# A change to a kernel

A Trainium2 kernel in raw Bass. Each change is traced through the code before it is run; then its result is given, and at the end why.

## The inputs

From the reference program:

~~~python
D_MODEL = 1024
BATCH = 1
SEQ = 256
DEPTH = 2
CHUNK = 64
HG_HEADS = 4
HG_DK = 128
HG_W = HG_HEADS * HG_DK
RET_HEADS = 4
RET_DK = 128
RET_DV = 256
RET_QK = RET_HEADS * RET_DK
RET_V = RET_HEADS * RET_DV
ML_HEADS = 4
ML_DK = 128
ML_DV = 256
ML_QK = ML_HEADS * ML_DK
ML_V = ML_HEADS * ML_DV
CONV_W = 4
D_FF = 4 * D_MODEL
EPS = 1e-6
GATE_CAP = 15.0
ROPE_BASE = 10000.0
N_EVEN = (DEPTH + 1) // 2
N_ODD = DEPTH // 2
EVEN_IN = 4 * HG_W + 2 * RET_QK + 2 * RET_V
EVEN_OUT = HG_W + RET_V
ODD_IN = 2 * ML_QK + 2 * ML_V + 2 * ML_HEADS
DEPTH_2 = 1
N_HEADS_ATTN = 8
HEAD_DIM = 64
ATTN_WIDTH = N_HEADS_ATTN * HEAD_DIM
MOBA_BLOCK = 256
MOBA_TOPK = 3
Q_CHUNK = 32
ROPE_THETA = 500000.0
ROT_DIM = HEAD_DIM // 4
CONV_WIDTH = 512
CONV_K = 3
N_BRANCH = 2
IN_COLS = 3 * ATTN_WIDTH + 3 * CONV_WIDTH + N_BRANCH * D_MODEL
N_GROUPS = 4
EXPERTS_PER_GROUP = 8
N_EXPERTS = N_GROUPS * EXPERTS_PER_GROUP
TOPK_IN_GROUP = 2
D_EXPERT = 512
MOE_BLOCK = 128
N_MOD = 6
def setup_inputs(seed=0):
    out = dict(first_inputs(seed))
    for name, value in second_inputs(seed + 1).items():
        if name != "x":
            out[name + "_2"] = value
    return out
def setup_inputs(seed=0):
    import zlib
    import numpy as np
    out = dict(_drawn_inputs(seed))
    spreads = {}
    factors = {'hg_lower_bound': 2.865,
     'od_conv_b': 6.742,
     'b_ada_2': 5.265,
     'g_norm1_2': 8.0,
     'g_norm2_2': 35.877,
     'g_q_2': 64.0,
     'g_k_2': 64.0,
     'conv_b_2': 64.0,
     'b_rg_2': 64.0,
     'b_re_2': 64.0,
     'w_pa_2': 3.709}
    for name, (base, spread) in spreads.items():
        noise = np.random.default_rng([zlib.crc32(name.encode()), seed]).standard_normal(out[name].shape)
        drawn = base * np.exp(spread * noise) if base else spread * noise
        out[name] = __import__('jax').numpy.asarray(drawn.astype(out[name].dtype))
    for name, factor in factors.items():
        out[name] = (out[name] * factor).astype(out[name].dtype)
    return out
~~~

## The kernel

This version passes the check below. Parts that the changes do not touch are left out, as marked.

~~~python
from contextlib import ExitStack
import numpy as np
import concourse.bass as bass
from concourse import mybir
F32 = mybir.dt.float32
ALU = mybir.AluOpType
ACT = mybir.ActivationFunctionType
AX = mybir.AxisListType
P = 128
T = 256
TT = T // P
D = 1024
KT = D // P
# ... lines 14 to 25 left out
BW = 4096
# ... lines 27 to 31 left out
B_EV_IN = 0
B_EV_OUT = B_EV_IN + EV_IN
B_MLP0 = B_EV_OUT + EV_OUT
B_OD_IN = B_MLP0 + MLP_B
B_OD_OUT = B_OD_IN + OD_IN
B_MLP1 = B_OD_OUT + OD_OUT
B_IN2 = B_MLP1 + MLP_B
B_PA = B_IN2 + 8
B_PB = B_IN2 + 10
B_IN2_AT = [B_IN2 + b for b in (0, 1, 2, 3, 4, 5, 6, 7, 9, 11)]
B_WO = B_IN2 + IN2 + PA + PB
B_MOE = B_WO + WO
ADA = 6
C_ID = 0
C_TRI = C_ID + P
C_CAU = C_TRI + P
C_NEG = C_CAU + P
C_SEL = C_NEG + 3 * P
C_CS2 = C_SEL + 4 * P
C_FIRST = C_CS2 + 4 * 8
C_ONE = C_FIRST + 8
C_PLACE = C_ONE + P
C_STEP = C_PLACE + 64
C_KEEP = C_STEP + 8
M_LEV = 0
M_DEC = M_LEV + 8 * P
M_CS = M_DEC + 4 * 3 * P
M_END = M_CS + 4 * 64
R_G = 0
R_CW = 32
R_CB = 64
R_G1, R_G2 = 72, 80
R_CW2 = 88
R_CB2 = 100
R_C = 104
R_END = 112
PROJ_BLOCKS = ([B_EV_IN + b for b in range(EV_IN)] + [B_OD_IN + b for b in range(OD_IN)]
               + B_IN2_AT)
SEVEN = ([B_EV_IN + b for b in (1, 2, 3, 8, 9)] + [B_OD_IN + b for b in (1, 2, 3, 5)]
         + B_IN2_AT[1:])
SUM_BUFS = ((0, 2, 3), (3, 0, 2), (2, 3, 0))
MIX_EV = [(6, 0, 1536, 0), (7, 1, 1536, 0), (4, 0, 4096, 4), (5, 0, 4608, 8), (6, 1, 4096, 4), (7, 1, 4608, 8)]
MIX_OD = [(4, 0, 2048, 0), (6, 1, 2048, 0), (5, 0, 2560, 4), (7, 1, 2560, 4)]
Y_BLOCKS = [B_EV_OUT + EV_OUT - 1, B_OD_OUT + OD_OUT - 1]
NGRP = FF // NB
AR_END = 14592
CAP = 32
GRP = 4
QUADS = NE // GRP
QB = 3 * GRP
MOE_BLOCKS = QUADS * QB
MOE_SLOTS = (10, 6, 7, 3, 1, 9, 5, 4, 2, 0, 8)
# ... lines 84 to 94 stand in the diff
    i = np.arange(P)
    s, t = i[:, None], i[None, :]
    keep = np.zeros((P, C_KEEP), np.float32)
    keep[:, C_ID:C_ID + P] = s == t
    keep[:, C_TRI:C_TRI + P] = (s <= t) & (s // CH == t // CH)
    keep[:, C_CAU:C_CAU + P] = s <= t
    neg = np.where(t > s, -BIG, 0.0)
    keep[:, C_NEG:C_NEG + P] = neg
    keep[:, C_NEG + 2 * P:C_NEG + 3 * P] = neg
    for h in range(4):
        keep[h, C_SEL + h * P:C_SEL + (h + 1) * P] = 1.0
    pos = np.arange(T, dtype=np.float32)
    half = 8
    inv = (500000.0 ** (-np.arange(0, 2 * half, 2, dtype=np.float32) / np.float32(2 * half))).astype(np.float32)
    ang = (pos[:, None] * inv[None, :]).astype(np.float32)
    for tt in range(TT):
        keep[:, C_CS2 + tt * 8:C_CS2 + tt * 8 + 8] = np.cos(ang[tt * P:(tt + 1) * P])
        keep[:, C_CS2 + 16 + tt * 8:C_CS2 + 16 + tt * 8 + 8] = np.sin(ang[tt * P:(tt + 1) * P])
    keep[:, C_FIRST:C_FIRST + 8] = np.arange(8, 0, -1)
    keep[:, C_ONE:C_ONE + P] = 1.0
    keep[:, C_PLACE:C_PLACE + 64] = np.arange(1, 65)
    keep[:, C_STEP:C_STEP + T // CAP] = np.arange(T // CAP) * CAP + 0.5
    mix = np.zeros((P, M_END), np.float32)
    mix[:, M_LEV:M_LEV + P] = s == t
    for n in range(7):
        m = 1 << n
        mix[:, M_LEV + (n + 1) * P:M_LEV + (n + 2) * P] = (
            (s // (2 * m) == t // (2 * m)) & (s // m % 2 == 0) & (t // m % 2 == 1))
    for h in range(4):
        lg = np.log1p(-np.exp2(-5.0 - h))
        at = M_DEC + h * 3 * P
        diag = np.where(s <= t, np.exp(lg * (t - s)), 0.0)
        mix[:, at:at + P] = diag
        mix[:, at + P:at + 2 * P] = np.exp(lg * (t + P - s))
        mix[:, at + 2 * P:at + 3 * P] = diag
    inv = (10000.0 ** (-np.arange(64, dtype=np.float32) / np.float32(64))).astype(np.float32)
    ang = (pos[:, None] * inv[None, :]).astype(np.float32)
    for tt in range(TT):
        mix[:, M_CS + tt * 64:M_CS + tt * 64 + 64] = np.cos(ang[tt * P:(tt + 1) * P])
        mix[:, M_CS + 128 + tt * 64:M_CS + 128 + tt * 64 + 64] = np.sin(ang[tt * P:(tt + 1) * P])
    return keep, mix
def block_program(nc, A, out):
    ctx = ExitStack()
    with ctx:
        sems = {}
        def sem(name):
            if name not in sems:
                sems[name] = ctx.enter_context(nc.semaphore(name))
            return sems[name]
        def sb(name, *shape):
            return ctx.enter_context(nc.sbuf_tensor(name, list(shape), F32))
        def sb_i(name, *shape):
            return ctx.enter_context(nc.sbuf_tensor(name, list(shape), mybir.dt.int32))
        X = sb("x_rows", P, TT, D)
        XH = sb("normalised", P, TT * D + KT * T)
        XN = XH[:, 0:TT * D].rearrange("p (t n) -> p t n", t=TT)
        HT = XH[:, TT * D:TT * D + KT * T].rearrange("p (k t) -> p k t", k=KT)
        PR = sb("proj_rows", P, TT, 10 * NB)
        W = sb("weights", P, WSLOTS, BW)
        AR = sb("arena", P, AR_END)
        W10 = sb("early_weights", P, BW)
# ... lines 156 to 159 left out
        MC = sb("mod_cols", P, 4, KT)
        GM = sb("gain_cols", P, 2, KT)
# ... lines 162 to 164 left out
        WR = sb("router_weights", P, KT, NG + NE)
        WG = sb("gate_weights", P, KT, 8)
        G4 = sb("gate_bias", 4, 4)
        PS = ctx.enter_context(nc.psum_tensor("PS", [P, 8, NB], F32))
# ... lines 169 to 177 left out
        K1 = 1024
# ... lines 179 to 216 left out
        AW = PRF[:, 6 * K1:10 * K1].rearrange("p (k n) -> p k n", k=KT)
# ... lines 218 to 245 left out
        LT = PRF[0:NG + NE, 2 * BW + D + 640:2 * BW + D + 640 + T]
        XG = X[:, 0, :].rearrange("p (k t) -> p k t", k=KT)
# ... lines 248 to 250 left out
        SEL1 = GA[:, 0, NB + T:D].rearrange("p (t e c) -> p t e c", t=TT, e=GRP)
        SELW = HN[:, 512:768].rearrange("p (t e c) -> p t e c", t=TT, e=GRP)
        YSB = PRF[:, 2 * BW:2 * BW + D]
# ... lines 254 to 261 left out
        def moe_slot(j):
            s = moe_block_slot(j)
            if s < WSLOTS:
                return W[:, s, :]
            if s < WSLOTS + 2:
                return PRF[:, (s - WSLOTS) * BW:(s - WSLOTS + 1) * BW]
            if s == WSLOTS + 4:
                return XH[:, 0:BW]
            if s == WSLOTS + 6:
                return W10[:, :]
            if s == WSLOTS + 5:
                return AR[:, 2 * K1:2 * K1 + BW]
            at = AR_END - (WSLOTS + 4 - s) * BW
            return AR[:, at:at + BW]
# ... lines 276 to 280 left out
        def fulls(b):
            return 16 * (b // SLOTS + 1)
        def n_type(w, at):
            return w[:, bass.ds(at, NB)].rearrange("(k p) n -> p k n", p=P)
        def k_type(w, at):
            return w[bass.ds(at, NB), :].rearrange("(k p) n -> p k n", p=P)
        def wn(s):
            return W[:, s, :].rearrange("p (k n) -> p k n", k=KT)
        def wk(s):
            return W[:, s, :].rearrange("p (k n) -> p k n", k=4)
        ROW_LOADS = [(R_G + 8 * (2 * l + i), 0, A["norm_g"][l, 2 * i].rearrange("(k p) -> k p", p=P))
                     for l in range(2) for i in range(2)]
        ROW_LOADS += [
            (R_CW, 0, A["od_conv_w"][0].rearrange("j (k p) -> (j k) p", p=P)),
            (R_CB, 0, A["od_conv_b"].rearrange("a (k p) -> (a k) p", p=P)),
            (R_G1, 0, A["g_norm1_2"].rearrange("a (k p) -> (a k) p", p=P)),
            (R_G2, 0, A["g_norm2_2"].rearrange("a (k p) -> (a k) p", p=P)),
            (R_CW2, 0, A["conv_w_2"][0].rearrange("j (k p) -> (j k) p", p=P)),
            (R_CB2, 0, A["conv_b_2"].rearrange("a (k p) -> (a k) p", p=P)),
            (R_C, 0, A["c_2"].rearrange("a (k p) -> (a k) p", p=P)),
            (0, P, A["b_ada_2"].rearrange("a (k p) -> (a k) p", p=P)),
        ]
        def row_loads(queue, loads):
            for at, col, src in loads:
                queue.dma_start(ROWS[at:at + src.shape[0], col:col + P], src).then_inc(sem("rows_in"), 16)
        def small_loads(ld):
            ld("head_in", HN[:, 0:128], A["ev_hg_norm_g"][0].partition_broadcast(P))
            ld("head_in", HN[:, 128:384], A["ev_ret_norm_g"][0].partition_broadcast(P))
            ld("head_in", HN[:, 384:640], A["od_ml_norm_g"][0].partition_broadcast(P))
            ld("head_in", HN[:, 640:704], A["g_q_2"][0].partition_broadcast(P))
            ld("head_in", HN[:, 704:768], A["g_k_2"][0].partition_broadcast(P))
            ld("router_in", RB[:, 0:NG], A["b_rg_2"][0].partition_broadcast(P))
            ld("router_in", RB[:, NG:NG + NE], A["b_re_2"][0].partition_broadcast(P))
            ld("router_in", WR[:, :, 0:NG], A["w_rg_2"][0].rearrange("(k p) n -> p k n", p=P))
            ld("router_in", WR[:, :, NG:NG + NE], A["w_re_2"][0].rearrange("(k p) n -> p k n", p=P))
            ld("gate_in", WG[:, :, :], A["od_w_in"][0, :, 6 * NB:6 * NB + 8].rearrange("(k p) n -> p k n", p=P))
            for g in range(2):
                ld("gate_in", G4[:, g:g + 1], A["od_gate_b"][0, g].rearrange("(h a) -> h a", a=1))
        block = ctx.enter_context(nc.Block())
        @block.sync
        def _(sp):
            def load(b, src):
                s = slot_of(b)
                if b >= SLOTS:
                    sp.wait_ge(sem("block_used"), b - SLOTS + 1)
                sp.dma_start(W[:, s, :].rearrange("p (k n) -> p k n", n=src.shape[2]), src)\
                  .then_inc(sem(f"slot{s}_full"), 16)
            xv = A["x"][0].rearrange("(t p) n -> p t n", p=P)
            sp.dma_start(IDN, A["keep"][:, 0:P]).then_inc(sem("const_in"), 16)
            for tt in range(TT):
                sp.dma_start(X[:, tt, :], xv[:, tt, :]).then_inc(sem(f"x{tt}_in"), 16)
            def ld(name, dst, src):
                sp.dma_start(dst, src).then_inc(sem(name), 16)
# ... lines 334 to 344 stand in the diff
                if b == 0:
                    ld("lb_in", LB, A["hg_lower_bound"].partition_broadcast(P))
                elif b == 2:
                    row_loads(nc.sync, ROW_LOADS[1:])
                    ld("mix_in", MX, A["mix"])
                    ld("mix_in", CK[:, P:C_KEEP], A["keep"][:, P:C_KEEP])
                elif b == 3:
                    small_loads(ld)
            for b in range(EV_OUT):
                load(B_EV_OUT + b, k_type(A["ev_w_out"][0], b * NB))
            def mlp_loads(l, base):
                w1, w2 = A["mlp_w1"][l], A["mlp_w2"][l]
                for b in range(MLP_B):
                    if b < NGRP:
                        load(base + b, n_type(w1, b * NB))
                    else:
                        load(base + b, k_type(w2, (b - NGRP) * NB))
                    if l == 0 and b == 2:
                        ld("ga_in", GA[:, 0, :], A["b_ada_2"][0, 2 * D:3 * D].partition_broadcast(P))
                        ld("ga_in", GA[:, 1, :], A["b_ada_2"][0, 5 * D:6 * D].partition_broadcast(P))
                    if 3 <= b < 3 + ADA:
                        j = ADA * l + b - 3
                        sp.wait_ge(sem("ada_free"), j + 1)
                        sp.dma_start(AW, n_type(A["w_ada_2"][0], j * NB)).then_inc(sem("ada_full"), 16)
            mlp_loads(0, B_MLP0)
            for b in range(OD_IN):
                load(B_OD_IN + b, n_type(A["od_w_in"][0], b * NB))
            for b in range(OD_OUT):
                load(B_OD_OUT + b, k_type(A["od_w_out"][0], b * NB))
            mlp_loads(1, B_MLP1)
            expert_load(0)
            for b in range(8):
                load(B_IN2_AT[b], n_type(A["w_in_2"][0], b * NB))
            load(B_PA, k_type(A["w_pa_2"][0], 0))
            load(B_IN2_AT[8], n_type(A["w_in_2"][0], 8 * NB))
            load(B_PB, k_type(A["w_pb_2"][0], 0))
            load(B_IN2_AT[9], n_type(A["w_in_2"][0], 9 * NB))
            for b in range(WO):
                load(B_WO + b, k_type(A["w_o_2"][0], b * NB))
            def slot_free(j, before):
                sp.wait_ge(sem("block_used"), before + (B_MOE + (j - NSLOT) // GRP * GRP + GRP))
            def last_load(x, half):
                e, at = NE - GRP + x, slice(half * NB, (half + 1) * NB)
# ... lines 388 to 397 stand in the diff
                    last_load(x, 0)
                for x in range(GRP):
                    last_load(x, 1)
            sp.wait_ge(sem("block_used"), B_PB + 1)
            expert_load(1)
            expert_load(2)
            sp.wait_ge(sem("block_used"), B_IN2_AT[9] + 1)
            expert_load(3)
            expert_load(4)
            sp.wait_ge(sem("part_sum"), len(SEVEN))
            expert_load(5)
            sp.wait_ge(sem("merged"), 2)
            expert_load(6)
            sp.wait_ge(sem("mg_T"), 3)
            expert_load(7)
            for c in range(2):
                sp.wait_ge(sem("block_used"), B_WO + c + 1)
# ... lines 415 to 426 stand in the diff
                for tt in range(TT):
                    sp.wait_ge(sem(f"x_final{tt}"), half + 1)
                    sp.dma_start(out_v[:, tt, at], X[:, tt, at]).then_inc(sem("out_stored"), 16)
            sp.wait_ge(sem("out_stored"), 64)
        @block.gpsimd
        def _(pool):
            powers = [0]
            def power(a, b, n, name, count):
                powers[0] += 1
                pool.wait_ge(sem(name), count)
                nc.gpsimd.tensor_scalar(ST[:, a:b], ST[:, a:b], 1.0 / n, EPS, ALU.mult, ALU.add)\
                    .then_inc(sem("mean_ready"), 1)
                pool.wait_ge(sem("mean_ready"), powers[0])
                nc.gpsimd.tensor_tensor(ST[:, a:b], ST[:, a:b], ST[:, 192:192 + b - a], ALU.pow)\
                    .then_inc(sem("rstd_ready"), 1)
            def mean_power(at, other, name, count):
                powers[0] += 1
                pool.wait_ge(sem(name), count)
                more = EPS if other is None else ST[:, other:other + 1]
                nc.gpsimd.tensor_scalar(ST[:, at:at + 1], ST[:, at:at + 1], more, 0.0 if other is None else EPS,
                                        ALU.add, ALU.add).then_inc(sem("mean_ready"), 1)
                pool.wait_ge(sem("mean_ready"), powers[0])
                nc.gpsimd.tensor_tensor(ST[:, at:at + 1], ST[:, at:at + 1], ST[:, 192:193], ALU.pow)\
                    .then_inc(sem("rstd_ready"), 1)
            def norm_powers(n):
                mean_power(0, None, "x_sq", 3 * n + 1)
                mean_power(1, 4, "x_sq", 3 * n + 3)
            def y_powers(r):
                mean_power(2, None, "y_sq", 3 * r + 1)
                mean_power(3, 5, "y_sq", 3 * r + 3)
            def gains(r, name, count):
                pool.wait_ge(sem(name), count)
                nc.gpsimd.dma_start(GB, A["norm_g"][r // 2, 1 + 2 * (r % 2)].partition_broadcast(P))\
                    .then_inc(sem("gain_in"), 16)
            nc.gpsimd.memset(ST[:, 192:224], -0.5).then_inc(sem("half_ready"), 1)
            pool.wait_ge(sem("half_ready"), 1)
            norm_powers(0)
            pool.wait_ge(sem("hg_kT"), 2)
            pool.wait_ge(sem("mix_in"), 32)
            for n in range(8):
                pool.wait_ge(sem("hg_exp"), n + 1)
                if n >= 2:
                    pool.wait_ge(sem("hg_prod"), n)
                nc.gpsimd.tensor_tensor(KS[n % 2], KTT, EX[n % 2].rearrange("p (a b) -> p a b", a=4),
                                        ALU.mult).then_inc(sem("hg_ks"), 1)
            pool.wait_ge(sem("proj_taken"), 6)
            x = PR[:, :, 2048:3072].rearrange("p t (h x d) -> p t h x d", x=2, d=64)
            r = RR.rearrange("p t (h x d) -> p t h x d", x=2, d=64)
            t1 = PR[:, 1, 0:512].rearrange("p (h d) -> p h d", h=8)
            t2 = PR[:, 1, 512:1024].rearrange("p (h d) -> p h d", h=8)
            steps = [0]
            def rope_step(out_, in0, in1, op):
# ... lines 479 to 512 left out
        def _(pe):
# ... lines 514 to 535 left out
            def proj_block(b, norm=None):
                s, n = slot_of(b), proj_n[0]
                pe.wait_ge(sem(f"slot{s}_full"), fulls(b))
                if n >= 2:
                    pe.wait_ge(sem("proj_taken"), n - 1)
                for tt in range(TT):
# ... lines 542 to 546 left out
                    for k in range(KT):
                        last = mm(PS[:, 2 * (n % 2) + tt, :], HT[:, k, tt * P:(tt + 1) * P], wn(s)[:, k, :],
                                  start=(k == 0), stop=(k == KT - 1))
                last.then_inc(sem("block_used"), 1)
                proj_n[0] += 1
            def seven_block(b):
# ... lines 553 to 559 left out
                def product(at, lhs, rhs, first):
                    for k in range(4):
                        last = mm(at, lhs[:, k, :], rhs[:, k, :], start=(first and k == 0), stop=(k == 3),
                                  skip_group_check=not first)
                    return last
                pe.wait_ge(sem(f"slot{s}_full"), fulls(b))
# ... lines 566 to 591 left out
            def out_block(b, lhs, k0, first, last_k, bank=0, mark=True, tile1=()):
                s = slot_of(b)
                pe.wait_ge(sem(f"slot{s}_full"), fulls(b))
                def step(tt, kk, n):
                    return mm(PS[:, bank + 2 * tt + n, :], lhs[:, k0 + kk, tt * P:(tt + 1) * P],
                              wk(s)[:, kk, n * NB:(n + 1) * NB],
                              start=(first and kk == 0), stop=(last_k and kk == 3))
# ... lines 599 to 712 left out
            def values(col, n, dens=None, tile0=None):
                pe.wait_ge(sem("score_p"), 4 * n)
                for tt in range(TT):
                    for h in range(4):
                        v = slice(col + h * RV_D, col + (h + 1) * RV_D)
# ... lines 718 to 736 left out
            def mlp(l, base, norm):
                keep_warm(7, 5)
                transpose_stream(norm)
                for g in range(NGRP):
                    b, h = base + g, g % 2
                    s = slot_of(b)
                    pe.wait_ge(sem(f"slot{s}_full"), fulls(b))
                    if g >= 2:
                        pe.wait_ge(sem("hid_relu"), 2 * (NGRP * l + g - 1))
                    for j in range(4):
                        for k in range(KT):
                            if g == 0 and j == 0 and k % 4 == 0:
                                pe.wait_ge(sem("hT_ready"), 4 * norm + 3 + k // 4)
                            last = mm(PS[:, 4 + 2 * h + j // 2, (j % 2) * T:(j % 2 + 1) * T],
                                      wn(s)[:, k, j * P:(j + 1) * P], HT[:, k, :],
                                      start=(k == 0), stop=(k == KT - 1))
# ... lines 753 to 762 left out
                top, low = slice(0, P), slice(P, T)
                for g in range(NGRP):
                    b, e = base + NGRP + g, g % 2
                    w = wk(slot_of(b))
                    pe.wait_ge(sem(f"slot{slot_of(b)}_full"), fulls(b))
# ... lines 768 to 787 left out
            for g in range(2):
                for k in range(KT):
                    last = mm(PS[0:4, 7, g * T:(g + 1) * T], WG[:, k, 4 * g:4 * g + 4], HT[:, k, :],
                              start=(k == 0), stop=(k == KT - 1))
# ... lines 792 to 838 left out
            def logits(h):
                pr = slice(64 * (h % 2), 64 * (h % 2) + 64)
# ... lines 841 to 858 left out
            for tt in range(TT):
                for h in range(AH):
                    o = PS[:, 6 + tt, h * AD:(h + 1) * AD]
                    v = slice(1024 + h * AD, 1024 + (h + 1) * AD)
# ... lines 863 to 893 left out
            open_rows(0)
            keep_warm(7, 2)
            transpose_stream(5, 1)
            pe.wait_ge(sem("router_in"), 64)
            for tt in range(TT):
                for k in range(KT):
                    if k == 0:
                        pe.wait_ge(sem("hT_ready"), 16 + TT + tt + 1)
                    elif k == 4:
                        pe.wait_ge(sem("hT_high"), TT + tt + 1)
                    last = mm(PS[0:NG + NE, 4 + tt, 0:P], WR[:, k, :], HT[:, k, tt * P:(tt + 1) * P],
                              start=(k == 0), stop=(k == KT - 1))
                last.then_inc(sem("router_raw"), 1)
            quad(6, [HT[:, j, 0:P] for j in range(4)]).then_inc(sem("h2_raw"), 1)
            pe.wait_ge(sem("router_taken"), 2)
            for tt in range(TT):
                last = nc.tensor.transpose(PS[:, 4, tt * 64:tt * 64 + NG + NE], LT[:, tt * P:(tt + 1) * P],
                                           IDN[0:NG + NE, 0:NG + NE])
            last.then_inc(sem("router_raw"), 1)
            quad(7, [HT[:, 4 + j, 0:P] for j in range(4)]).then_inc(sem("h2_raw"), 1)
            for half in range(2):
                pe.wait_ge(sem("h2_rows"), half + 1)
                quad(6 + half, [HT[:, 4 * half + j, P:T] for j in range(4)]).then_inc(sem("h2_raw"), 1)
            pe.wait_ge(sem("x_new"), 15)
            open_rows(1)
            pe.wait_ge(sem("router_taken"), TT + 1)
            keep_warm(5, 1)
            pe.wait_ge(sem("chosen"), 1)
            mm(PS[:, 4, 0:NE], CK[:, C_CAU:C_CAU + P], SEL[:, 0, :], start=True, stop=True)
            mm(PS[:, 4, NE:2 * NE], ONE, SEL[:, 0, :], start=True, stop=False)
            mm(PS[:, 4, NE:2 * NE], CK[:, C_CAU:C_CAU + P], SEL[:, 1, :], start=False, stop=True)
            mm(PS[:, 4, 64:64 + NE], ONE, SEL[:, 0, :], start=True, stop=False)
            mm(PS[:, 4, 64:64 + NE], ONE, SEL[:, 1, :], start=False, stop=True).then_inc(sem("places_raw"), 1)
            pe.wait_ge(sem("h2_rows"), 4)
            def gather():
                for dt in range(KT):
                    for tt in range(TT):
                        last = mm(PS[:, 6 + dt // 4, (dt % 4) * P:(dt % 4 + 1) * P], H2R[:, tt, dt * P:(dt + 1) * P],
                                  SEL1[:, tt, :, :], start=(tt == 0), stop=(tt == TT - 1))
                    if dt % 4 == 3:
                        last.then_inc(sem("ex_gather"), 1)
            def scatter(half, last_quad=False):
                for tt in range(TT):
                    last = mm(PS[:, 2 * tt + half, :], SWT[:, tt * P:(tt + 1) * P], YSB[:, half * NB:(half + 1) * NB],
                              start=False, stop=last_quad, skip_group_check=True)
                    if last_quad:
                        last.then_inc(sem(f"moe_half{half}"), 1)
            def quad_of_experts(q, r):
                n = r * QUADS + q
                last_quad = q == QUADS - 1
                def arrived(kind):
                    for x in range(GRP):
# ... lines 946 to 963 stand in the diff
                    pe.wait_ge(sem("ex_y1"), n)
                    for half in range(2):
                        scatter(half)
                pe.wait_ge(sem("ex_hid"), n + 1)
                for j in range(4):
                    last = nc.tensor.transpose(PS[:, 4, j * P:(j + 1) * P], HIDR[:, j * P:(j + 1) * P], IDN)
                last.then_inc(sem("ex_T"), 1)
                pe.wait_ge(sem("ex_weights"), n + 1)
                for tt in range(TT):
                    last = nc.tensor.transpose(PS[:, 5, tt * P:(tt + 1) * P],
                                               SELW[:, tt, :, :].rearrange("p e c -> p (e c)"), IDN)
                last.then_inc(sem("ex_swT_raw"), 1)
                if not last_quad:
                    pe.wait_ge(sem("ex_places"), n + 2)
                    gather()
                pe.wait_ge(sem("ex_hT"), n + 1)
                if not last_quad:
                    arrived(2)
                for half in range(2):
                    if last_quad:
                        if half:
                            pe.wait_ge(sem("ex_swT"), n + 1)
                            pe.wait_ge(sem("ex_y0"), n + 1)
                            scatter(0, True)
                            keep_warm(4, 1)
                        pe.wait_ge(sem(f"last{half}_full"), r * (16 * GRP) + 16 * GRP)
                    else:
                        pe.wait_ge(sem(("ex_xg0", "ex_xg1")[half]), n + 2)
                    for kk in range(4):
                        for x in range(GRP):
                            w = moe_slot(q * QB + 2 * GRP + x).rearrange("p (k n) -> p k n", k=4)
                            last = mm(PS[CAP * x:CAP * (x + 1), 6 + half, :], HIDT[:, kk, CAP * x:CAP * (x + 1)],
                                      w[:, kk, half * NB:(half + 1) * NB], start=(kk == 0), stop=(kk == 3),
                                      tile_position=(0, CAP * x))
                    if half == 0:
                        last.then_inc(sem("ex_y_raw"), 1)
                last.then_inc(sem("block_used"), GRP)
            def expert_round(r):
                pe.wait_ge(sem("ex_places"), r * QUADS + 1)
                gather()
                for q in range(QUADS):
                    quad_of_experts(q, r)
                pe.wait_ge(sem("ex_y1"), r * QUADS + QUADS)
                scatter(1, True)
            expert_round(0)
            n_rounds = rounds(pe)
            with pe.If(n_rounds > 1):
                with pe.Fori(1, n_rounds) as r:
                    expert_round(r)
        @block.scalar
        def _(act):
            a = nc.scalar.activation
# ... lines 1016 to 1021 left out
            def evac(cols, func, scale=1.0):
                n = n_proj[0]
                act.wait_ge(sem("block_used"), PROJ_BLOCKS[n] + 1)
                src = PS[:, 2 * (n % 2):2 * (n % 2) + 2, :]
                a(PR[:, :, cols:cols + NB], src, func, scale=scale).then_inc(sem("proj_taken"), 1)
                n_proj[0] += 1
                act.wait_ge(sem("proj_taken"), n + 1)
            def part(b, i):
# ... lines 1030 to 1032 left out
                src = PS[:, bank + 1, T:NB] if i == 1 else PS[:, bank, 0:T]
                act.wait_ge(sem("proj_part"), 5 * m + i + 1)
                a(part_rows(b)[:, at:at + T], src, ACT.Copy).then_inc(sem("part_read"), 1)
# ... lines 1036 to 1050 left out
            LEFT, RIGHT = slice(0, NB), slice(NB, D)
            PIECES = ((0, slice(0, D), 0), (1, LEFT, 1), (1, RIGHT, 4))
# ... lines 1053 to 1109 left out
            def squares(src, dst, wait, v, name):
                act.wait_ge(sem(wait), v)
                a(dst, src, ACT.Square).then_inc(sem(name), 1)
# ... lines 1113 to 1120 left out
            def shifted_norm(n):
                for tt in range(TT):
                    act.wait_ge(sem("xT_ready"), 4 * n + 2 * tt + 2)
                    for k in range(4, KT):
# ... lines 1125 to 1171 left out
            def mlp_square(l):
                for i, (tt, at, to) in enumerate(((0, slice(0, D), 2), (1, RIGHT, 5), (1, LEFT, 3))):
# ... lines 1174 to 1211 left out
            def head_squares(tt):
                act.wait_ge(sem("ml_o"), tt + 1)
                for h in range(4):
                    at = slice(h * RV_D, (h + 1) * RV_D)
# ... lines 1216 to 1302 left out
            for q in range(4):
                tt, half = q // 2, q % 2
                act.wait_ge(sem("h2_raw"), q + 1)
                a(H2R[:, tt, :].rearrange("t (k p) -> t p k", k=KT)[:, half * 64:(half + 1) * 64, :],
                  PS[:, 6 + half, :].rearrange("t (p k) -> t p k", k=KT), ACT.Copy).then_inc(sem("h2_rows"), 1)
# ... lines 1308 to 1314 left out
            def quad_of_experts(n, last_quad):
                act.wait_ge(sem("block_used"), n * QB + (B_MOE + GRP))
# ... lines 1317 to 1336 left out
        def _(dve):
# ... lines 1338 to 1341 left out
                ins.then_inc(sem("dve_step"), 1)
                dve.wait_ge(sem("dve_step"), chain[0])
# ... lines 1344 to 1351 left out
            def norm(gain, shift=None):
# ... lines 1353 to 1359 left out
                for q in range(4):
                    tt, half = q // 2, q % 2
                    dst = HT[:, 4 * half:4 * half + 4, tt * P:(tt + 1) * P]
                    src = PS[:, 4 + q, :].rearrange("p (k t) -> p k t", k=4)
                    if shift is None:
                        dve.wait_ge(sem("xT_ready"), 4 * n + q + 1)
                        v.tensor_tensor(dst, src, colb(gain[:, 4 * half:4 * half + 4], P), ALU.mult)\
                            .then_inc(sem("hT_ready"), 1)
                    elif half == 0:
                        dve.wait_ge(sem("xT_ready"), 4 * n + q + 1)
                        for j in range(4):
                            k = 4 * half + j
                            last = v.tensor_scalar(dst[:, j, :], src[:, j, :], gain[:, k:k + 1], shift[:, k:k + 1],
# ... lines 1373 to 1375 left out
            def residual(r):
                LEFT, RIGHT = slice(0, NB), slice(NB, D)
# ... lines 1378 to 1385 left out
                scaled(0, slice(0, D), 1)
                rstd()
                added(0, slice(0, D), 1)
                first, second = (RIGHT, LEFT) if r % 2 else (LEFT, RIGHT)
                scaled(1, first, 2)
# ... lines 1391 to 1407 left out
            def col_sums(b):
# ... lines 1409 to 1412 left out
                dve.wait_ge(sem(f"slot{s}_full"), fulls(b))
# ... lines 1414 to 1442 left out
            def head_norm(src, sq, groups, width, g, gate, tmp, name, value, gate_at=None):
                v.tensor_reduce(ST[:, 16:16 + groups], sq, AX.X, ALU.add).then_inc(sem("sums_ready"), 1)
                rstd()
                link(v.tensor_tensor(tmp, src, colb(ST[:, 16:16 + groups], width), ALU.mult))
# ... lines 1447 to 1513 left out
            def masked(n):
                dve.wait_ge(sem("hg_prod"), n + 1)
                bank = 4 + 2 * (n % 2)
                src = PS[:, bank:bank + 2, :].rearrange("p b (h t) -> p (b h) t", h=4)
                mask = midb(MX[:, M_LEV + n * P:M_LEV + (n + 1) * P], 8)
                if n == 0:
                    tell(v.tensor_tensor(SC, src, mask, ALU.mult), "hg_masked", 1)
                else:
                    t = TMP.rearrange("p (g t) -> p g t", g=8)
                    link(v.tensor_tensor(t, src, mask, ALU.mult))
# ... lines 1524 to 1563 left out
            def hidden_sums(l, g):
# ... lines 1565 to 1567 left out
                at = slice(2 * g, 2 * g + 2)
# ... lines 1569 to 1572 left out
            def weight_sums(l, base, g):
# ... lines 1574 to 1577 left out
                dve.wait_ge(sem(f"slot{s}_full"), fulls(b))
# ... lines 1579 to 1584 left out
            def ada_sums(j):
# ... lines 1586 to 1588 left out
                for k in range(1, KT):
                    step = v.scalar_tensor_tensor(acc, AW[:, k, :], CS[:, k:k + 1], acc, ALU.mult, ALU.add)
                    if k < KT - 1:
# ... lines 1592 to 1752 left out
            for h in range(AH):
# ... lines 1754 to 1756 left out
                if h % 4 == 3:
                    hs = slice(h - 3, h + 1)
# ... lines 1759 to 1813 left out
                    y = PS[:, 2 * tt:2 * tt + 2, :].rearrange("p a b -> p (a b)")[:, at]
                    link(v.tensor_tensor(XN[:, tt, at], y, GA[:, 0, at], ALU.mult))
                    tell(v.tensor_tensor(X[:, tt, at], X[:, tt, at], XN[:, tt, at], ALU.add), "x_new", 13 + i)
            gated_residual(((0, slice(0, D), "y_done", 5), (1, slice(0, NB), "y_done", 6),
                            (1, slice(NB, D), "block_used", B_WO + WO)))
            norm(GM[:, 1, :], MC[:, 2, :])
            for tt in range(TT):
                dve.wait_ge(sem("router_raw"), tt + 1)
                v.tensor_copy(LT[:, tt * P:(tt + 1) * P], PS[0:NG + NE, 4 + tt, 0:P]).then_inc(sem("router_taken"), 1)
            dve.wait_ge(sem("router_raw"), TT + 1)
            scratch = PRF[:, 2 * BW + D:2 * BW + 2 * D]
            L = scratch[:, 0:TT * (NG + NE)].rearrange("p (t n) -> p t n", t=TT)
            link(v.tensor_tensor(L, PS[:, 4, 0:128].rearrange("p (t n) -> p t n", t=2)[:, :, 0:NG + NE],
                                 midb(RB[:, :], TT), ALU.add))
            dve.sem_inc(sem("router_taken"), 1)
            gl = L[:, :, 0:NG]
            el = L[:, :, NG:NG + NE].rearrange("p t (g e) -> p t g e", g=NG)
            def st(at, a, b, c=1):
                at += 128
                flat = scratch[:, at:at + a * b * c]
                if c == 1:
                    return flat.rearrange("p (a b) -> p a b", a=a)
                return flat.rearrange("p (a b c) -> p a b c", a=a, b=b)
            def first_max(x, width, mx, hot):
                link(v.tensor_reduce(mx, x, AX.X, ALU.max))
                link(v.tensor_tensor(hot, x, colb(mx, width), ALU.is_equal))
                link(v.tensor_tensor(hot, hot, midb(CK[:, C_FIRST:C_FIRST + width], TT), ALU.mult))
                link(v.tensor_reduce(ST[:, 140:142], hot, AX.X, ALU.max))
                link(v.tensor_tensor(hot, hot, colb(ST[:, 140:142], width), ALU.is_equal))
            hg = st(0, TT, NG)
            first_max(gl, NG, ST[:, 64:66], hg)
            tell(v.tensor_tensor(ST[:, 72:80].rearrange("p (t g) -> p t g", t=TT), gl, colb(ST[:, 64:66], NG),
                                 ALU.subtract), "r_rows", 1)
            sel = st(64, TT, EG, NG)
            for tt in range(TT):
                link(v.tensor_tensor(sel[:, tt, :, :], el[:, tt, :, :].rearrange("p g e -> p e g"),
                                     midb(hg[:, tt, :], EG), ALU.mult))
            le = st(192, TT, EG)
            link(v.tensor_reduce(le, sel, AX.X, ALU.add))
            h1, h2 = st(256, TT, EG), st(320, TT, EG)
            first_max(le, EG, ST[:, 66:68], h1)
            link(v.scalar_tensor_tensor(le, h1, -BIG, le, ALU.mult, ALU.add))
            first_max(le, EG, ST[:, 68:70], h2)
            tell(v.tensor_tensor(ST[:, 96:98], ST[:, 68:70], ST[:, 66:68], ALU.subtract), "r_rows", 2)
            link(v.tensor_tensor(st(384, TT, EG), h1, h2, ALU.add))
            for tt in range(TT):
                link(v.tensor_tensor(SEL[:, tt, :].rearrange("p (g e) -> p g e", g=NG), colb(hg[:, tt, :], EG),
                                     midb(st(384, TT, EG)[:, tt, :], NG), ALU.mult))
            dve.sem_inc(sem("chosen"), 1)
            PLACE = CK[:, C_PLACE:C_PLACE + CAP].unsqueeze(1).unsqueeze(1).to_broadcast([P, TT, GRP, CAP])
            def of_quad(table, i):
                return table[:, :, bass.ds(i * GRP, GRP)].unsqueeze(3).to_broadcast([P, TT, GRP, CAP])
            def places(i):
                v.tensor_tensor(SEL1, PLACE, of_quad(RK, i), ALU.is_equal).then_inc(sem("ex_places"), 1)
            dve.wait_ge(sem("places_raw"), 1)
            link(v.tensor_tensor(RK, PS[:, 4, 0:2 * NE].rearrange("p (t e) -> p t e", t=TT), SEL, ALU.mult))
            link(v.tensor_reduce(ST[:, 0:1], PS[:, 4, 64:64 + NE], AX.X, ALU.max))
            places(0)
            link(v.tensor_scalar(ST[:, 4:12], CK[:, C_STEP:C_STEP + T // CAP], ST[:, 0:1], None, ALU.is_lt))
            link(v.tensor_reduce(ST[:, 1:2], ST[:, 4:12], AX.X, ALU.add))
            link(v.tensor_copy(RNDS[:, :], ST[:, 1:2]))
            dve.sem_inc(sem("rounds"), 1)
            dve.wait_ge(sem("r_exp"), 2)
            link(v.tensor_reduce(ST[:, 100:102], ST[:, 80:88].rearrange("p (t g) -> p t g", t=TT), AX.X, ALU.add))
            link(v.tensor_scalar(ST[:, 102:104], ST[:, 98:100], 1.0, None, ALU.add))
            link(v.tensor_tensor(ST[:, 102:104], ST[:, 102:104], ST[:, 100:102], ALU.mult))
            link(v.reciprocal(ST[:, 102:104], ST[:, 102:104]))
            link(v.tensor_tensor(ST[:, 98:100], ST[:, 98:100], ST[:, 102:104], ALU.mult))
            link(v.tensor_tensor(h1, h1, colb(ST[:, 102:104], EG), ALU.mult))
            link(v.tensor_tensor(h2, h2, colb(ST[:, 98:100], EG), ALU.mult))
            link(v.tensor_tensor(h1, h1, h2, ALU.add))
            for tt in range(TT):
                link(v.tensor_tensor(CWC[:, tt, :].rearrange("p (g e) -> p g e", g=NG), colb(hg[:, tt, :], EG),
                                     midb(h1[:, tt, :], NG), ALU.mult))
            def weights(n, i):
                dve.wait_ge(sem("ex_places"), n + 1)
                v.tensor_tensor(SELW, SEL1, of_quad(CWC, i), ALU.mult).then_inc(sem("ex_weights"), 1)
            def take_gather(n):
                dve.wait_ge(sem("ex_gather"), n * 2 + 2)
                v.tensor_copy(XG[:, 4:8, :], PS[:, 7, :].rearrange("p (k t) -> p k t", k=4))\
                    .then_inc(sem("ex_xg1"), 1)
            def quad_of_experts(n, i, last_quad):
                dve.wait_ge(sem("ex_silu"), n + 1)
                dve.wait_ge(sem("block_used"), n * QB + (B_MOE + 2 * GRP))
                v.tensor_tensor(HIDR.rearrange("s (k p) -> s p k", k=4), SGU.rearrange("s (p k) -> s p k", k=4),
                                PS[:, 5, :].rearrange("s (p k) -> s p k", k=4), ALU.mult).then_inc(sem("ex_hid"), 1)
                if not last_quad:
                    dve.wait_ge(sem("ex_weights"), n + 1)
                    places(i + 1)
                dve.wait_ge(sem("ex_swT_raw"), n + 1)
                v.tensor_copy(SWT, PS[:, 5, 0:T]).then_inc(sem("ex_swT"), 1)
                if not last_quad:
                    weights(n + 1, i + 1)
                    take_gather(n + 1)
                dve.wait_ge(sem("ex_y_raw"), n + 1)
                v.tensor_tensor(YSB[:, 0:NB], PS[:, 6, :], GA[:, 1, 0:NB], ALU.mult).then_inc(sem("ex_y0"), 1)
                dve.wait_ge(sem("block_used"), n * QB + (B_MOE + QB))
                v.tensor_tensor(YSB[:, NB:D], PS[:, 7, :], GA[:, 1, NB:D], ALU.mult).then_inc(sem("ex_y1"), 1)
            def next_round(r):
                v.tensor_scalar(RK, RK, -float(CAP), None, ALU.add).then_inc(sem("next_places"), 1)
                dve.wait_ge(sem("next_places"), r + 1)
                places(0)
            weights(0, 0)
            take_gather(0)
            with dve.Fori(0, QUADS - 1) as i:
                quad_of_experts(i, i, False)
            quad_of_experts(QUADS - 1, QUADS - 1, True)
            next_round(0)
            n_rounds = rounds(dve)
            with dve.If(n_rounds > 1):
                with dve.Fori(1, n_rounds) as r:
                    weights(r * QUADS, 0)
                    take_gather(r * QUADS)
# ... lines 1927 to 1937 left out
def kernel(**inputs):
# ... lines 1939 to 1946 left out
    for name, a in arrays.items():
        A[name[3:]] = nc.dram_tensor(name, a.shape, F32, kind="ExternalInput").ap()
    out = nc.dram_tensor("out", (1, T, D), F32, kind="ExternalOutput").ap()
# ... lines 1950 to 1952 left out
~~~

## The check

Each version is built for the chip and then run in the instruction-level simulator with its race detector on. The run must end, and the outputs must be finite and agree with the reference within bounds. A version can fail by a data race, a semaphore race, a deadlock, NaN or inf, wrong values, a read of memory that it has not written, or a refusal by the build. The simulator fills memory that was never written with NaN and refuses most reads of bytes that still belong to an earlier tile. The race detector takes semaphore waits and drains, with what follows from them, as order. Queue order serves between TensorE's matmuls and transposes, except in the row-tile case below; on another engine it does not order a compute instruction's write after an earlier compute instruction's read, whatever the distance. It also counts as data races, when nothing orders them, two engines on one PSUM bank and 32-partition quadrant, reads included; two matmuls from different row tiles of one tiling mode into one bank and quadrant; and two Pool instructions in which different Q7 cores both read or both write the same 16 partitions, the cores being counted from each operand's start partition. A wait on an engine's compute instruction covers its earlier compute instructions. Most reads of SBUF or PSUM bytes last written under another tensor's name are refused, padding included.

## Change 1, to the kernel above

~~~diff
--- before.py
+++ after.py
@@ -84,11 +84,13 @@
 NSLOT = len(MOE_SLOTS)
 def moe_block_slot(j):
     return MOE_SLOTS[j % NSLOT]
+def moe_loads(j):
+    return 2 if NSLOT <= j < NSLOT + GRP else 1
 def moe_fulls(j):
-    return len([i for i in range(j) if moe_block_slot(i) == moe_block_slot(j)])
+    return sum(moe_loads(i) for i in range(j + 1) if moe_block_slot(i) == moe_block_slot(j))
 LAST_SLOTS = tuple(moe_block_slot(j) for j in range(MOE_BLOCKS - GRP, MOE_BLOCKS))
 def moe_slot_fills(s):
-    return len([i for i in range(MOE_BLOCKS) if moe_block_slot(i) == s])
+    return sum(moe_loads(i) for i in range(MOE_BLOCKS) if moe_block_slot(i) == s)
 def ring_fulls(s):
     return len([b for b in range(B_MOE) if b % SLOTS == s]) if s < SLOTS else 0
 def shape_constants():
@@ -334,11 +336,11 @@
             w1f = A["w1_2"][0].rearrange("e d f -> (e d) f")
             w3f = A["w3_2"][0].rearrange("e d f -> (e d) f")
             w2f = A["w2_2"][0].rearrange("e d f -> (e d) f")
-            def expert_load(j):
+            def expert_load(j, at=slice(0, BW)):
                 q, kind, x = j // QB, j % QB // GRP, j % GRP
                 e = q * GRP + x
                 src = (w1f[e * D:(e + 1) * D], w3f[e * D:(e + 1) * D], w2f[e * DE:(e + 1) * DE])[kind]
-                sp.dma_start(moe_slot(j), src.rearrange("(p k) n -> p (k n)", p=P))\
+                sp.dma_start(moe_slot(j)[:, at], src.rearrange("(p k) n -> p (k n)", p=P)[:, at])\
                   .then_inc(sem(f"slot{moe_block_slot(j)}_full"), 16)
             for b in range(EV_IN):
                 load(B_EV_IN + b, n_type(A["ev_w_in"][0], b * NB))
@@ -388,10 +390,17 @@
                 src = w2f[e * DE:(e + 1) * DE].rearrange("(p k) n -> p k n", p=P)
                 dst = moe_slot(MOE_BLOCKS - GRP + x).rearrange("p (k n) -> p k n", k=4)
                 sp.dma_start(dst[:, :, at], src[:, :, at]).then_inc(sem(f"last{half}_full"), 16)
-            def round_loads(first, before):
-                for j in range(first, MOE_BLOCKS - GRP):
-                    if j >= NSLOT:
-                        slot_free(j, before)
+            def round_loads(first, before, r):
+                for j in range(first, NSLOT):
+                    expert_load(j)
+                sp.wait_ge(sem("first_rows"), r + 1)
+                for j in range(NSLOT, NSLOT + GRP):
+                    expert_load(j, slice(0, K1))
+                for j in range(NSLOT, NSLOT + GRP):
+                    slot_free(j, before)
+                    expert_load(j, slice(K1, BW))
+                for j in range(NSLOT + GRP, MOE_BLOCKS - GRP):
+                    slot_free(j, before)
                     expert_load(j)
                 for x in range(GRP):
                     slot_free(MOE_BLOCKS - GRP + x, before)
@@ -415,12 +424,12 @@
                 expert_load(8 + c)
             sp.wait_ge(sem("h2_raw"), 4)
             expert_load(10)
-            round_loads(NSLOT, 0)
+            round_loads(NSLOT, 0, 0)
             n_rounds = rounds(sp)
             with sp.If(n_rounds > 1):
                 with sp.Fori(1, n_rounds) as r:
                     sp.wait_ge(sem("block_used"), r * MOE_BLOCKS + B_MOE)
-                    round_loads(0, r * MOE_BLOCKS)
+                    round_loads(0, r * MOE_BLOCKS, r)
             out_v = out[0].rearrange("(t p) n -> p t n", p=P)
             for half in range(2):
                 at = slice(half * NB, (half + 1) * NB)
@@ -946,18 +955,21 @@
                         j = q * QB + kind * GRP + x
                         s = moe_block_slot(j)
                         fills = moe_slot_fills(s) - (0 if s not in LAST_SLOTS else 1)
-                        pe.wait_ge(sem(f"slot{s}_full"), r * (16 * fills) + 16 * (ring_fulls(s) + moe_fulls(j) + 1))
+                        pe.wait_ge(sem(f"slot{s}_full"), r * (16 * fills) + 16 * (ring_fulls(s) + moe_fulls(j)))
                 pe.wait_ge(sem("ex_xg0"), n + 1)
-                pe.wait_ge(sem("ex_xg1"), n + 1)
                 for kind in range(2):
                     arrived(kind)
                     if q:
                         pe.wait_ge(sem(("ex_hT", "ex_swT")[kind]), n)
                     for k in range(KT):
+                        if kind == 0 and k == KT // 2:
+                            pe.wait_ge(sem("ex_xg1"), n + 1)
                         for x in range(GRP):
                             w = moe_slot(q * QB + kind * GRP + x).rearrange("p (k n) -> p k n", k=KT)
                             last = mm(PS[CAP * x:CAP * (x + 1), 4 + kind, :], XG[:, k, CAP * x:CAP * (x + 1)],
                                       w[:, k, :], start=(k == 0), stop=(k == KT - 1), tile_position=(0, CAP * x))
+                        if q == 0 and kind == 0 and k == 1:
+                            last.then_inc(sem("first_rows"), 1)
                     last.then_inc(sem("block_used"), GRP)
                 if q:
                     pe.wait_ge(sem("ex_y0"), n)
~~~

### Trace

1. The hunks, in order.
   - Hunk 1: new `moe_loads(j)` gives 2 for j = 11..14, else 1. `moe_fulls` now counts through j itself, and `moe_slot_fills` sums loads.
   - Hunk 2: `expert_load` takes a column slice `at`, applied to the slot and to the DRAM view.
   - Hunk 3: `round_loads` gains `r`, a wait on new semaphore `first_rows`, and a split load of j = 11..14 into columns 0:K1 and K1:BW.
   - Hunk 4: both callers pass `r` (0, then the loop register).
   - Hunk 5: `arrived` drops its `+ 1`. The `ex_xg1` wait moves to k = 4 of kind 0. `first_rows` is incremented at k = 1 of kind 0 in quad 0. Banks touched: 4 and 5.

2. Which blocks share slots? With `MOE_SLOTS = (10, 6, 7, 3, 1, 9, 5, 4, 2, 0, 8)`, NSLOT is 11. Blocks 0, 1, 2, 3 use slots 10, 6, 7, 3, and blocks 11, 12, 13, 14 use the same four in the same order. Blocks 0..3 are quad 0, kind 0, x = 0..3. Block 11 is quad 0, kind 2, x = 3; blocks 12..14 are quad 1, kind 0, x = 0..2. So the four early-filled slots are exactly the four weights of the first kind-0 loop.

3. Do the semaphore totals agree? Slot 10 starts with block 0: `moe_fulls(0)` = 1, where the old form gave 0 + 1. Block 11 gives 1 + 2 = 3, so PE waits for 48 above the ring count. Block 22 gives 4, a wait of 64. An unsplit slot such as slot 1 gives 1 for block 4 and 2 for block 15, as the old form plus one did. Slot 3 adds `ring_fulls(3)` as before. Every printed use is in `arrived`, and its `+ 1` is removed.

4. Do later rounds agree? `moe_slot_fills` adds one for each of slots 10, 6, 7, 3, matching the extra DMA per round. With 32 experts in groups of 4, QUADS is 8 and MOE_BLOCKS is 96; blocks 92..95 have indices 4..7 modulo 11, hence slots 1, 9, 5, 4. `LAST_SLOTS` is disjoint from the split slots, so the subtraction of 1 touches none of them. Round 1 on slot 10 begins at the true total of round 0.

5. Can two DMAs on one slot semaphore satisfy a wait early? The Trainium skill's DMA page warns that, with two in flight on one semaphore, an intermediate count does not say which bytes landed. The wait for block 11 is for 48: 16 from block 0, already reached when PE began kind 0, plus all 16 of each part. No wait stands at 32. For block 12 the count is formed the same way over slot 6. The wait for block 0 at 16 is also safe from part-one increments, because SP issues them only after `first_rows`, which PE raises after passing that wait. Full count means both parts landed.

6. Do the early columns overwrite unread weights? The w1 view is `"p (k n) -> p k n", k=KT`, with KT = 8 and n = 512. K1 = 1024 is therefore k = 0 and k = 1 exactly. The increment stands after the x loop under `q == 0 and kind == 0 and k == 1`, so `last` is the x = 3 matmul of k = 1. The eight matmuls x = 0..3 of k = 0, 1 precede it. The TensorE page of the Trainium skill states that matmuls start and complete in program order, so its completion covers all eight reads. Later matmuls k = 2..7 read columns 1024:4096, disjoint from the DMA.

7. Is the rest protected? For j = 11..14, `slot_free` computes `(j - 11) // 4 * 4 + 4` = 4, so SP waits `block_used` at B_MOE + 4. PE reaches that with `last.then_inc(sem("block_used"), GRP)` after k = 7, x = 3. Columns 1024:4096 are then written. For j = 15 the threshold is 8, with blocks 4..7 finished, and for j = 22 it is 12, when block 11 in slot 10 has been used. Before block 22 is loaded, PE has also waited for both parts of block 11, so the two generations of writes are ordered.

8. Are the sliced operands legal and correctly placed? W1 source rows, 1024 by 512, become 128 by 4096 through `(p k) n -> p (k n)`; w2, 512 by 1024, becomes 128 by 4096 with k = 4. Both slices have widths 1024 and 3072 on both sides and cover the row once. For block 11, column range 0:1024 is its k = 0 row and 1024:4096 its k = 1..3. The SBUF destinations are two-dimensional with partitions in dim 0. `K1` is set before the function bodies use it.

9. Could SP and PE wait on each other? SP issues block 10 and then waits `first_rows` at 1. PE needs blocks 0..3, already issued, and the gather, to reach k = 1. The `ex_xg1` wait comes later at k = 4, and its producer is DVE after `ex_gather`, whose increments PE made before the quad. SP then needs B_MOE + 4, reached without any new load. Block 11 is not needed until `arrived(2)`, after kinds 0 and 1 and `ex_hT`. In round r, `range(0, 11)` loads come first, then the wait for r + 1; PE raises `first_rows` once per round because q is a Python index inside the Fori body. No cycle appears.

10. Does moving `ex_xg1` let PE read XG too early? Kind 0 reads `XG[:, k, ...]`. DVE's copy writes `XG[:, 4:8, :]` from bank 7 and raises `ex_xg1`; k = 4 is the first such read and the wait stands before its x loop. Indices k = 0..3 remain behind `ex_xg0`. The ACT copy raising it is in left-out lines; bank 6, guarded by the same semaphore in the y products, fits the other half. Kind 1 runs after the moved wait.

11. Did the old wait also protect bank 4? In quad 0, DVE reads bank 4 in the RK product and the `reduce` to `ST[:, 0:1]`, both linked before `places(0)`. PE waited `ex_places` before `gather()`, so both reads are over. In a middle quad, say q = 3, the previous reader of the transposed hidden in bank 4 is covered by `ex_hT` at n, still before k = 0. DVE's concurrent copy uses bank 7, and its SWT read of bank 5 is covered by `ex_swT` before kind 1. In the first quad of round 1, the y matmuls of round 0 already followed `ex_hT`. Closed.

12. Do banks 6 and 7 lose protection? The next `gather()` writes them after both kinds, hence after `ex_xg1` at n + 1. For q > 0, `ex_y0` and `ex_y1` at n also precede it. In the last quad, the half-1 product into bank 7 has no n + 2 wait, but the `ex_y1` wait at n already covers the previous DVE read. The k = 4 wait is present in all eight quads, since its condition does not depend on q.

13. Does earlier prefetch hit an alias still used by DVE's routing work? Its destinations are W10, W slot 3 and two AR ranges. The complete ranges were filled by blocks 0..3 earlier, and PE has consumed their first columns. No new address is introduced, so routing tables could not survive there even before this load. The new semaphore has one incrementing engine and one waiting engine; thresholds 1, 2, ... match its rounds.

14. The riskiest access is the DMA into columns 0:1024 while PE still reads the same slots at k = 2..7. It closes on the k = 1, x = 3 increment and the exact 512-column stride. Split counts, round totals, moved XG wait and PSUM reuse also close. What remains uncertain is confined to left-out ACT and helper lines. The forecast is a pass.

Verdict before the run: it passes the check (chance of passing: 91 in 100).

### Result

The version passed the check. It also gave the right result on a Trainium2 chip.

## Why change 1 passed

A near version failed with a data race:

~~~text
PsumBankConflict: PSUM bank conflict (core 0): PE WRITE(PS) and the earlier DVE READ(PS) both use PSUM bank 4, partitions 0-31, and nothing orders them: the earlier instruction is DVE instruction #670 and engine PE is only synchronized with DVE instructions through #669.
Prior Instruction I-8117 : DVE TensorReduce out=[dt.float32@stats_set:[[256, 128], [1, 1]]] in=[dt.float32@PS_set+2112:[[4096, 128], [1, 32]]] op=AluOpType.max axis=AxisListType.X  update:S[dve_step]++1
[cut]
~~~

From that version to this one:

~~~diff
--- before.py
+++ after.py
@@ -1880,6 +1880,6 @@
             dve.wait_ge(sem("places_raw"), 1)
             link(v.tensor_tensor(RK, PS[:, 4, 0:2 * NE].rearrange("p (t e) -> p t e", t=TT), SEL, ALU.mult))
+            link(v.tensor_reduce(ST[:, 0:1], PS[:, 4, 64:64 + NE], AX.X, ALU.max))
             places(0)
-            link(v.tensor_reduce(ST[:, 0:1], PS[:, 4, 64:64 + NE], AX.X, ALU.max))
             link(v.tensor_scalar(ST[:, 4:12], CK[:, C_STEP:C_STEP + T // CAP], ST[:, 0:1], None, ALU.is_lt))
             link(v.tensor_reduce(ST[:, 1:2], ST[:, 4:12], AX.X, ALU.add))
~~~

The easiest place to break was PSUM bank 4, where quad 0's kind-0 matmuls write. Change 1 moves `pe.wait_ge(sem("ex_xg1"), n + 1)` to k = 4. Before, that wait also covered everything DVE did before `take_gather(0)`, including the `v.tensor_reduce` that reads `PS[:, 4, 64:64 + NE]`. At k = 0 PE now has, from printed DVE lines, only the `ex_places` wait taken before `gather()`. It is enough because the reduce stands before `places(0)`: by the check's statement, a wait on an engine's compute instruction covers its earlier compute instructions.

The near version puts the reduce after `places(0)`. Its message names DVE #670, a max reduce at offset 2112 = 4 * 512 + 64, and says PE is synchronized only through #669, likely `places(0)`. The PE write is likely a first kind-0 matmul at x = 0, partitions 0-31; its id is not printed. The PSUM page states that a TensorE write and a VectorE read of one bank and quadrant collide even at different addresses.

The early DMA into columns 0:1024 holds as well: `first_rows` rises on the k = 1, x = 3 matmul, TensorE matmuls complete in program order, and each k takes 512 columns.

The trace in hindsight. Step 11 decided the case: it asked whether the moved wait had also protected bank 4, and closed it on the reduce standing before `places(0)`, the very order the near version breaks. Step 14 ranked the early DMA as riskier; the near run shows the bank 4 reader was the narrower point. Step 10 rested on the left-out ACT copy that raises `ex_xg0`, and step 11 on the left-out ACT producer of `ex_hT`. The pass settles both for the simulator's run, and the chip gave the right result. Whether rounds after the first ran is not shown.

To carry over. When a wait is moved later inside a matmul loop, list every earlier read and write that the wait also covered, and check that each access of the loop's PSUM bank or operands is still covered by a wait that stands before the loop uses that bank or those bytes.
